# A change to a kernel

A Trainium2 kernel in raw Bass. Each change is traced through the code before it is run; then its result is given, and at the end why.

## The inputs

From the reference program:

~~~python
D_MODEL = 1024
BATCH = 1
SEQ = 512
DEPTH = 1
GRID_W = 64
CTX_LEN = 256
D_MIX = D_MODEL
SSD_WIDTH = D_MIX // 2
SSD_HEADDIM = 64
SSD_HEADS = SSD_WIDTH // SSD_HEADDIM
SSD_GROUPS = 2
HEADS_PER_GROUP = SSD_HEADS // SSD_GROUPS
SSD_STATE = 128
SSD_CONV = 3
SSD_CHUNK = 128
XBC_WIDTH = SSD_WIDTH + 2 * SSD_GROUPS * SSD_STATE
FNET_WIDTH = D_MIX // 4
FNET_GROUPS = 4
FNET_GDIM = FNET_WIDTH // FNET_GROUPS
POOL_WINDOWS = (2, 4, 8, 16)
POOL_WIDTH = D_MIX // 4
POOL_GDIM = POOL_WIDTH // len(POOL_WINDOWS)
D_FF = 256 * ((8 * D_MODEL // 3 + 255) // 256)
FFN_CONV = 3
OFF_Z = 0
OFF_XBC = OFF_Z + SSD_WIDTH
OFF_DT = OFF_XBC + XBC_WIDTH
OFF_FNET = OFF_DT + 2 * SSD_HEADS
OFF_POOL = OFF_FNET + FNET_WIDTH
N_IN = OFF_POOL + POOL_WIDTH
ALPHA = (2.0 * DEPTH) ** 0.25
BETA = (8.0 * DEPTH) ** -0.25
EPS = 1e-6
DEPTH_2 = 2
BLOCK = 128
WINDOW = 128
ROPE_BASE = 10000.0
N_MOD = 6
D_FF_2 = 4 * D_MODEL
A_HEADS = 4
A_HEAD_DIM = D_MODEL // 8
A_GATES = 4 * A_HEADS
def setup_inputs(seed=0):
    out = dict(first_inputs(seed))
    for name, value in second_inputs(seed + 1).items():
        if name != "x":
            out[name + "_2"] = value
    return out
def setup_inputs(seed=0):
    import zlib
    import numpy as np
    out = dict(_drawn_inputs(seed))
    spreads = {}
    factors = {'ctx': 8.0,
     'c_ctx': 8.0,
     'b_ada': 3.841,
     'ssd_conv_b': 8.0,
     'ssd_d': 8.0,
     'ssd_norm_w': 4.563,
     'pool_scale': 7.954,
     'ffn_conv_b': 8.0,
     'norm1_g_2': 3.568,
     'mlstm_norm_g_2': 8.0,
     'swa_q_norm_g_2': 8.0,
     'swa_k_norm_g_2': 8.0,
     'swa_sink_2': 8.0,
     'c_q_norm_g_2': 8.0,
     'c_k_norm_g_2': 8.0}
    for name, (base, spread) in spreads.items():
        noise = np.random.default_rng([zlib.crc32(name.encode()), seed]).standard_normal(out[name].shape)
        drawn = base * np.exp(spread * noise) if base else spread * noise
        out[name] = __import__('jax').numpy.asarray(drawn.astype(out[name].dtype))
    for name, factor in factors.items():
        out[name] = (out[name] * factor).astype(out[name].dtype)
    return out
~~~

## The kernel

This version passes the check below. Parts that the changes do not touch are left out, as marked.

~~~python
from contextlib import ExitStack
from itertools import zip_longest
import numpy as np
import concourse.bass as bass
from concourse import mybir
F32 = mybir.dt.float32
F32R = mybir.dt.float32r
ALU = mybir.AluOpType
ACT = mybir.ActivationFunctionType
AX_X = mybir.AxisListType.X
P = 128
D = 1024
KT = D // P
LAT, CTX = 512, 256
TOK = LAT + CTX
CH = 128
NLAT, NCTX = LAT // CH, CTX // CH
NCH = NLAT + NCTX
BOTH = [(0, LAT), (LAT, CTX)]
ONLY_LAT = [(0, LAT)]
# ... lines 21 to 49 left out
    for n, half in ((ROT32, 32), (ROT64, 64)):
# ... lines 51 to 66 left out
    pos = np.arange(LAT)
# ... lines 68 to 83 left out
        self.sem, self.base = sem, 0
    def at(self, n):
        return self.base + n
    def close(self, n):
        self.base += n
class Order:
    def __init__(self, sem):
        self.sem, self.n = sem, 0
# ... lines 92 to 97 left out
def program(nc, w, out):
    ctx = ExitStack()
    with ctx:
        def sb(name, shape, scope=None, dtype=F32):
            return (scope or ctx).enter_context(nc.sbuf_tensor(name, shape, dtype))
# ... lines 103 to 106 left out
        xT = sb("xT", [P, KT, TOK])
# ... lines 108 to 121 left out
        ps = ctx.enter_context(nc.psum_tensor("ps", [P, 8, 512], F32))
        mixer, stage = ctx.enter_context(ExitStack()), ctx.enter_context(ExitStack())
        def own_memory(name):
            return sb("big" + name, [P, 24576], stage)
        hT, big = sb("hT0", [P, KT, TOK], mixer), own_memory("0")
        ident, ones, blk64 = mats[:, IDENT, :], mats[:, ONES, :], mats[:, BLK64, :]
# ... lines 128 to 131 left out
        mm_done = ctx.enter_context(nc.semaphore("mm_done"))
        loaded = tally("loaded")
        stored = tally("stored")
        mm_free = tally("mm_free")
        mm_free_v = tally("mm_free_v")
# ... lines 137 to 140 left out
        S = {}
        def named(*names):
            for n in names:
                if n not in S:
                    S[n] = tally(n)
            return {n: S[n] for n in names}
        stream = []
        signals = [0]
# ... lines 149 to 157 left out
        W = {}
# ... lines 159 to 166 left out
        DOWN_GROUPS = [(6 * g, min(6, FT - 6 * g)) for g in range(4)]
# ... lines 168 to 262 left out
        def turns(eng, count, period, body, peel=0):
# ... lines 264 to 275 left out
        def at(i, period, j):
            return j if i is None else i * period + j
# ... lines 278 to 298 left out
        def transpose_close(groups):
            tr_ready.close(len(groups))
            tr_free_v.close((len(groups) + 1) // 2)
            tr_free_a.close(len(groups) // 2)
# ... lines 303 to 421 left out
            def close(self):
                for names, n in ((("sum", "mean", "spread_m"), len(self.ranges) * self.centre),
                                 (("centered",), len(self.tiles) * self.centre),
                                 (("sq", "sq_used", "scaled", "out"), len(self.tiles)),
                                 (("std", "recip", "spread"), len(self.ranges)),
                                 (("hi", "lo"), len(self.tiles) * (self.split is not None))):
                    for name in names:
                        self.N[name].close(n)
# ... lines 430 to 457 left out
            def close(self):
                N["hi"].close(len(self.tiles))
                for name in ("lo", "lo_v"):
                    N[name].close(len(self.tiles) // 2)
# ... lines 462 to 467 left out
        def turn_wait(eng, t, v, i, per_turn):
            eng.wait_ge(t.sem, t.at(v) if i is None else i * per_turn + t.at(v))
        def ada_slab(pe, which, n, a, i=None, slabs=0, per_turn=0):
# ... lines 471 to 516 left out
                def _(sp):
                    load_slabs(sp, done[0] + NS)
                @block.tensor
                def _(pe):
                    def slab(i, j):
                        ada_slab(pe, which, slab0 + j, j, i, NS, NS)
                        if j or i is not None:
                            ada_tiles(pe, j - 1, i, NS)
                    turns(pe, count, NS, slab, 1)
                    ada_tiles(pe, count - 1)
                @block.scalar
                def _(act):
                    turns(act, count, NS, lambda i, j: ada_take(act, slab0 + j, j, i, NS, NS), 1)
                @block.vector
                def _(dve):
                    ada_finish(dve, lay, 0, count, bias_col, gain_cols)
            ada_close(count)
        def tile_of(buf, t, n, t0=0, width=None):
# ... lines 535 to 540 left out
        def units_stage(slab0, units, norm, narrow, bias_rows, cleared=(), ada=None,
# ... lines 542 to 589 left out
            with nc.Block() as block:
                @block.sync
                def _(sp):
                    if narrow is not None:
                        sp.dma_start(wnarrow[:, :, :], narrow.rearrange("(k p) n -> p k n", p=P))\
                          .then_inc(loaded.sem, 16)
                    load_slabs(sp, done[0] + NS)
                @block.tensor
                def _(pe):
# ... lines 599 to 609 left out
                    for r in range(2):
# ... lines 611 to 613 left out
                        for k in range(KT):
                            for u in mine:
# ... lines 616 to 620 left out
                                if k == KT - 1:
                                    ins.then_inc(mm_done, 1)
# ... lines 623 to 625 left out
                    for u, (n, x) in enumerate(flat):
# ... lines 627 to 639 left out
                        for k in range(KT):
                            if x[0] == "tile":
                                _, m, t0, nt, _, _ = x
                                ins = pe.matmul(ps[:, u % 4, 0:nt], slab[:, k, m * P:(m + 1) * P],
                                                hT[:, k, t0:t0 + nt], start=(k == 0), stop=(k == KT - 1))
                            else:
                                _, c, c0, nt, _, _ = x
                                ins = pe.matmul(ps[:, u % 4, 0:nt], hT[:, k, c * CH:(c + 1) * CH],
                                                slab[:, k, c0:c0 + nt], start=(k == 0), stop=(k == KT - 1))
                        ins.then_inc(mm_done, 1)
# ... lines 650 to 676 left out
                def _(pool):
                    for view, value in cleared:
                        pool.memset(view, value).then_inc(S["cleared"].sem, 1)
                @block.scalar
                def _(act):
# ... lines 682 to 686 left out
                    for u, (n, x) in enumerate(flat):
# ... lines 688 to 690 left out
                        act.wait_ge(mm_done, signals[slab_of(n)] + m + 1)
                        act.activation(x[4], ps[:, u % 4, 0:x[3]] if len(x[4].shape) == 2 else
                                       ps[:, u % 4, 0:x[3]].rearrange("p (h d) -> p h d", d=x[4].shape[2]),
                                       ACT.Copy, scale=x[5] or 1.0).then_inc(mm_free.sem, 1)
# ... lines 695 to 709 left out
            S["cleared"].close(len(cleared))
            if narrow is not None:
                loaded.close(16)
                S["narrow"].close(1)
# ... lines 714 to 720 stand in the diff
            history = []
            prev_w = None
            for items, reps in segments:
                seg = {"items": [], "reps": reps, "half0": half, "ns": len(items),
                       "sig": signals[items[0][1] + len(items)] - signals[items[0][1]]}
                kinds0 = dict(kinds)
                for it in items:
                    if it[0] == "ada":
                        seg["items"].append({"ada": it[1:]})
                        continue
# ... lines 731 to 740 stand in the diff
                    prev_w = x
                    seg["items"].append(x)
                seg["halves"] = half - seg["half0"]
                seg["kinds"] = {k: kinds[k] - kinds0[k] for k in kinds}
# ... lines 745 to 750 left out
                if reps > 1:
                    n_u = sum(len(x["units"]) for x in seg["items"] if "n" in x)
                    assert n_u % w_units == 0
                    history = history + [(k, v + seg["kinds"][k] * (reps - 1)) for k, v in history[-n_u:]]
                    prev_w = dict(prev_w, n=prev_w["n"] + seg["ns"] * (reps - 1))
# ... lines 756 to 764 left out
            def next_w(s, seg, pos, i):
# ... lines 766 to 768 left out
                first = next(x for x in seg["items"] if "n" in x)
                if i is not None:
                    return first, i + 1, seg
                if s + 1 < len(segs):
                    nxt = segs[s + 1]
                    return next(x for x in nxt["items"] if "n" in x), (None if nxt["reps"] == 1 else 0), nxt
                return None
# ... lines 776 to 787 stand in the diff
                def low(pool, x, i, seg, m):
                    turn_wait(pool, SW["w_hi"], x["half"] + m + 1, i, seg["halves"])
                    pool.tensor_tensor(w_lo[m][:, 0:x["kt"], :],
                                       ring[:, x["n"] % NS, 0:x["kt"], m * P:(m + 1) * P],
# ... lines 792 to 800 stand in the diff
                @block.tensor
                def _(pe):
                    norm.pe(pe)
                    def body(s, seg, i):
                        late = []
                        for x in seg["items"]:
                            if "ada" in x:
                                n, which, a = x["ada"]
                                ada_slab(pe, which, n, a, i, seg["ns"], seg["adas"])
                                late.append(a)
                                if len(late) > 2:
# ... lines 812 to 817 stand in the diff
                                if r == 0:
                                    turn_wait(pe, SW["w_lo"], x["half"] + m + 1, i, seg["halves"])
                                if un["reuses"] is not None:
                                    k_, v = un["reuses"]
                                    turn_wait(pe, F[k_], v + 1, i, seg["kinds"][k_])
                                for k in range(x["kt"]):
# ... lines 824 to 826 left out
                                    o = ps[:, un["bank"], 0:nt]
                                    pe.matmul(o, w_hi[m][:, k, :], h, start=(k == 0), stop=False)
                                    pe.matmul(o, w_hi[m][:, k, :], l, start=False, stop=False)
                                    ins = pe.matmul(o, w_lo[m][:, k, :], h, start=False, stop=(k == x["kt"] - 1))
# ... lines 831 to 836 stand in the diff
                        after_of["pe"](pe)
                @block.scalar
                def _(act):
                    x = next(x for x in segs[0]["items"] if "n" in x)
# ... lines 841 to 843 left out
                    def body(s, seg, i):
                        for pos, x in enumerate(seg["items"]):
# ... lines 846 to 848 left out
                            nxt = next_w(s, seg, pos, i)
                            for m in range(2):
                                if nxt is not None:
                                    high(act, *nxt, m)
# ... lines 853 to 858 stand in the diff
                @block.gpsimd
                def _(pool):
                    x = next(x for x in segs[0]["items"] if "n" in x)
                    for m in range(2):
# ... lines 863 to 899 left out
        COL = {}
# ... lines 901 to 926 left out
        COL["swa_q"] = sum(x.shape[0] for x in col_rows)
        COL["swa_k"] = COL["swa_q"] + 1
        n_rows = COL["swa_k"] + 1
        assert n_rows <= 768
# ... lines 931 to 937 stand in the diff
        for g in range(n_lots):
            n = min(P, n_rows - g * P)
            groups.append(([row_in[0:n, g, :]], cols[:, g * P:g * P + n]))
        for k in range(KT):
# ... lines 942 to 944 left out
        with nc.Block() as block:
            @block.sync
            def _(sp):
                n_loads = 0
                def load(dst, src):
                    nonlocal n_loads
                    sp.dma_start(dst, src).then_inc(loaded.sem, 16)
# ... lines 952 to 974 left out
            def _(dve):
                dve.wait_ge(loaded.sem, loaded.at(16 * n_small[0]))
                v_order.step(dve, dve.tensor_copy(d_in.rearrange("p (h q) -> p h q", h=2),
                                                  small[0:4, 0:2].unsqueeze(2).to_broadcast([4, 2, 64])))
                transpose_out(dve, groups, 0)
            @block.tensor
            def _(pe):
                pe.wait_ge(loaded.sem, loaded.at(16 * n_small[0]))
                pe.wait_ge(v_order.sem, 1)
                transpose_pe(pe, groups)
            @block.scalar
            def _(act):
                act.wait_ge(loaded.sem, loaded.at(16 * n_small[0]))
                a = rows[:, A_ROW:A_ROW + 16]
                a_order.step(act, act.activation(a, a, ACT.Exp))
                act.activation(a, a, ACT.Copy, scale=-1.0)
                transpose_out(act, groups, 1)
# ... lines 992 to 996 left out
            def _(dve):
                dve.memset(sil[:, :, :, :], 0.0).then_inc(S["cleared"].sem, 1)
            @block.scalar
            def _(act):
                act.wait_ge(S["cleared"].sem, S["cleared"].at(1))
                for n, (a, b) in enumerate((("c", "c_ctx"), ("c2", "c_ctx2"))):
                    act.activation(sil[:, n, :, 0], cols[:, COL[a]:COL[a] + 8], ACT.Silu)
                    act.activation(sil[:, n, :, 1], cols[:, COL[b]:COL[b] + 8], ACT.Silu)
# ... lines 1005 to 1025 left out
        units = []
# ... lines 1027 to 1094 left out
            def _(act):
                act.wait_ge(v_order.sem, dve_abs[0])
                act.activation(t_a, t_a, ACT.Exp, scale=-1.0).then_inc(S["exp_ln"].sem, 1)
                act.wait_ge(v_order.sem, dve_abs[1])
                act.activation(t_c, t_b, ACT.Ln).then_inc(S["exp_ln"].sem, 1)
# ... lines 1100 to 1104 left out
        seg = tmp[:, 3072:4096].rearrange("p (b h n) -> p b h n", b=2, h=4)
# ... lines 1106 to 1111 left out
        groups = []
# ... lines 1113 to 1118 left out
            def _(pe):
                transpose_pe(pe, groups)
            @block.vector
            def _(dve):
                transpose_out(dve, groups, 0)
            @block.scalar
            def _(act):
                transpose_out(act, groups, 1)
# ... lines 1127 to 1143 left out
            def _(dve):
                dve.wait_ge(S["cs"].sem, S["cs"].at(1))
                v_order.step(dve, dve.tensor_scalar(neg_cs, ps[:, 0, 0:n16], -1.0, None, ALU.mult))
                dve.tensor_tensor(decay, ps[:, 1, 0:n16], neg_cs, ALU.add).then_inc(S["log_decay"].sem, 1)
                dve.memset(tmp[:, 1024:2048], 0.0)
            @block.scalar
            def _(act):
                act.wait_ge(S["log_decay"].sem, S["log_decay"].at(1))
                act.activation(e_tot, ps[:, 1, 0:n16], ACT.Exp)
                act.activation(decay, decay, ACT.Exp)
                for q in range(2):
                    act.wait_ge(S["cb"].sem, S["cb"].at(4 * (q + 1)))
                    act.activation(tmp[:, q * 512:(q + 1) * 512], ps[:, 2 + q, :], ACT.Copy)
# ... lines 1157 to 1165 left out
        R = named("xdt", "bc", "seg", "lmat", "erow", "m", "cdec", "y", "y_out", "ds", "state")
        sig = lambda ins, n: ins.then_inc(R[n].sem, 1)
        wait = lambda eng, n, v: eng.wait_ge(R[n].sem, R[n].at(v))
# ... lines 1169 to 1299 left out
        R = named("zero", "silu", "y", "sq", "var", "std", "w12", "w12_out", "ftok", "ftok_out", "dft", "pooled", "pool")
        with nc.Block() as block:
            @block.gpsimd
            def _(pool):
                sig(pool.memset(small[:, :], 0.0), "zero")
                sig(pool.memset(sums, 0.0), "zero")
# ... lines 1306 to 1318 left out
            def _(act):
# ... lines 1320 to 1329 left out
                for t in range(2):
# ... lines 1331 to 1338 left out
                    act.activation(hT[:, 4 + t, 0:LAT], ps[:, 5, :], ACT.Copy).then_inc(mm_free.sem, 1)
# ... lines 1340 to 1348 left out
            def _(pe):
                for t in range(4):
                    wait(pe, "sq", t + 1)
                    sig(pe.matmul(ps[:, t // 2, :], ones, squares[:, t % 3, :], start=(t % 2 == 0),
                                  stop=(t % 2 == 1)), "var")
                pe.wait_ge(loaded.sem, loaded.at(16 * 11))
# ... lines 1355 to 1378 left out
            def _(dve):
# ... lines 1380 to 1385 left out
                dve.wait_ge(loaded.sem, loaded.at(16 * 11))
# ... lines 1387 to 1417 left out
        def add_gated(gate):
            lay = cur[0]
            def take(t, r, bank):
# ... lines 1421 to 1424 left out
            return take
        def alpha_x(dve):
            for k in range(KT):
                v_order.step(dve, dve.tensor_scalar(xT[:, k, 0:LAT], xT[:, k, 0:LAT], ALPHA, None, ALU.mult))
# ... lines 1429 to 1435 stand in the diff
                    return [sb(f"{name}_{what}_{p}", [P, tiles, n], scope, F32R) for p in ("hi", "lo")]
# ... lines 1437 to 1449 stand in the diff
        def ffn_parts(what, tiles, n):
            return [sb(f"ffn_{what}_{p}", [P, tiles, n], ffn, F32R) for p in ("hi", "lo")]
        h_parts = ffn_parts("h", KT, LAT)
        NW, SLOTS = 3, 12
        w_hi, w_lo = zip(*(ffn_parts(f"w{b}", KT, P) for b in range(NW)))
# ... lines 1455 to 1457 left out
        norm = modulated(1, True, xT, None, ONLY_LAT, (*h_parts, sums), post)
        R = named("alpha", "centre", "conv", "gelu", "prod", "a_hi", "a_lo", "drained")
# ... lines 1460 to 1464 left out
        w_units = [u for u in ffn_units if u[0] != "ada"]
# ... lines 1466 to 1483 left out
        wait = lambda eng, n, v: eng.wait_ge(R[n].sem, R[n].at(v))
        with nc.Block() as block:
            @block.sync
            def _(sp):
                load_slabs(sp, done[0] + NS)
            @block.tensor
            def _(pe):
# ... lines 1491 to 1493 left out
                first = ups[0:2]
                for k in range(KT):
                    norm.ready(pe, 0, k)
                    for v, (_, n, m, kt, _, _) in enumerate(first):
                        if k == 0:
                            pe.wait_ge(SW["w_lo"].sem, SW["w_lo"].at(v + 1))
# ... lines 1500 to 1503 left out
                        if k == KT - 1:
                            ins.then_inc(mm_done, 1)
                for u in ffn_units:
# ... lines 1507 to 1512 left out
                    kind, n, m, kt = u[0:4]
                    i = index_of[u]
                    pe.wait_ge(SW["w_lo"].sem, SW["w_lo"].at(i + 1))
                    if kind == "up":
                        v = up_no[u]
                        bank, hi, lo, k0 = v % 4, h_parts[0], h_parts[1], 0
                        if v >= 4:
                            wait(pe, "conv", v - 3)
                    else:
                        d, g = down_no[u], u[4]
                        bank, hi, lo, k0 = down_bank(d), a_hi, a_lo, DOWN_GROUPS[g][0] % SLOTS
# ... lines 1524 to 1536 left out
                    ins.then_inc(mm_done, 1)
# ... lines 1538 to 1540 left out
            def _(act):
# ... lines 1542 to 1546 left out
                                   ACT.Copy).then_inc(SW["w_hi"].sem, 1)
# ... lines 1548 to 1551 left out
                for u in ffn_units:
# ... lines 1553 to 1574 left out
                    if j is not None:
                        for m in range(2):
                            t = 2 * j + m
                            wait(act, "prod", t + 1)
                            if t >= SLOTS:
                                act.wait_ge(mm_done, group_end[t // 6 - 2])
                            sig(act.activation(a_hi[:, t % SLOTS, :], sum_tile(j, 0, m), ACT.Copy), "a_hi")
            @block.gpsimd
            def _(pool):
                def low(i):
                    _, n, m, kt = w_units[i][0:4]
                    pool.wait_ge(SW["w_hi"].sem, SW["w_hi"].at(i + 1))
                    pool.tensor_tensor(w_lo[i % NW][:, 0:kt, :], ring[:, n % NS, 0:kt, m * P:(m + 1) * P],
                                       w_hi[i % NW][:, 0:kt, :].bitcast(F32), ALU.subtract)\
                        .then_inc(SW["w_lo"].sem, 1)
# ... lines 1590 to 1609 left out
            def _(dve):
# ... lines 1611 to 1616 left out
                for u in w_units:
                    if u[0] == "down":
                        dve.wait_ge(mm_done, end_of(u))
# ... lines 1620 to 1626 left out
                    j, half = u[4], u[5]
                    v_at, first = v_order.n, up_no[u] - 1
                    for tap_no, tap in enumerate(TAPS):
                        dy, dx = tap // 3 - 1, tap % 3 - 1
                        y0, y1, x0, x1 = max(0, -dy), GRID_H - max(0, dy), max(0, -dx), GRID_W - max(0, dx)
                        for m in range(2):
                            tile = FT * half + 2 * j + m
                            o = on_grid(sum_tile(j, half, m))[:, y0:y1, x0:x1]
                            if tap_no == 0:
                                wait(dve, "centre", first + m + 1)
# ... lines 1637 to 1656 left out
        hT, big = sb("hT1", [P, KT, TOK], mixer), own_memory("1")
        post = post_norm("ln2_g", "ln2_b")
        def mlp_stage(layer, ranges):
            with ExitStack() as scope:
# ... lines 1661 to 1664 left out
                w_parts = list(zip(parts("w0", KT, P), parts("w1", KT, P)))
                norm = modulated(1, False, xT, None, ranges, (*h_parts, sb(f"h{layer}", [P, 4, LAT], scope)))
                mlp(layer, ranges, norm, h_parts, m_parts, w_parts)
        def mlp(layer, ranges, norm, h_parts, m_parts, w_parts):
            (h_hi, h_lo), (m_hi, m_lo) = h_parts, m_parts
            n_r = len(ranges)
            R = named("m_hi", "m_lo")
            gated = add_gated(40)
            first = W[f"mlp_{layer}"]
            n_u, per_q = 2 * n_r, 8 * n_r
            relus = [squares[:, b, :] for b in range(3)] + [rstd[:, 0:LAT]]
# ... lines 1676 to 1683 stand in the diff
                def high(dve, i, m):
# ... lines 1685 to 1703 stand in the diff
                    hooks["k"] = lambda pe, i, k, r: norm.ready(pe, r, k)
                return relu, hooks
            def back(q, j):
                def take(i, m, r, bank, un):
                    if q:
# ... lines 1709 to 1715 stand in the diff
                items, last_w2 = [], n
                for j in range(4):
                    take, hooks = hidden(q, j, last_w2)
                    items.append(("w", n, KT, (h_hi, h_lo, 0), ranges, "act", take, hooks))
# ... lines 1720 to 1724 left out
                for j in range(4):
                    take, hooks = back(q, j)
# ... lines 1727 to 1732 left out
            segments = [segments[0], (segments[1][0], 2), segments[3]]
            after = None
            if layer == 0:
                after = lambda dve: ada_finish(dve, 2, 0, 24, COL["b_ada2_1"], (COL["norm1_1"], COL["norm2_1"]))
# ... lines 1737 to 1742 left out
        def head_norms(jobs, load=None):
# ... lines 1744 to 1746 left out
            with nc.Block() as block:
                @block.sync
                def _(sp):
                    if load is not None:
                        load(sp)
                @block.tensor
                def _(pe):
                    for u, (src, n, _, hd_mat, hd) in enumerate(jobs):
                        pe.wait_ge(R["sq"].sem, R["sq"].at(u + 1))
                        if u >= 4:
                            pe.wait_ge(R["std"].sem, R["std"].at(u - 3))
                        pe.matmul(ps[:, u % 4, 0:n], hd_mat, squares[:, u % 3, 0:n], start=True, stop=True)\
                          .then_inc(R["var"].sem, 1)
                @block.scalar
                def _(act):
# ... lines 1762 to 1768 left out
                    for u, (src, n, _, _, _) in enumerate(jobs):
                        if u >= 3:
                            act.wait_ge(R["var"].sem, R["var"].at(u - 2))
                        act.activation(squares[:, u % 3, 0:n], src, ACT.Square).then_inc(R["sq"].sem, 1)
# ... lines 1773 to 1776 left out
                def _(dve):
                    for u, (src, n, gain, _, _) in enumerate(jobs):
                        t = temps[u % 2][:, 0:n]
                        dve.wait_ge(R["std"].sem, R["std"].at(u + 1))
                        v_order.step(dve, dve.reciprocal(t, t))
                        v_order.mark(dve.scalar_tensor_tensor(src, src, gain, t, ALU.mult, ALU.mult))
# ... lines 1783 to 1788 left out
                def _(pe):
                    for u, t in enumerate(tiles):
                        if u >= 4:
                            pe.wait_ge(R["sin"].sem, R["sin"].at(u - 3))
                        pe.matmul(ps[:, u % 4, :], mats[:, rot, :], t, start=True, stop=True)\
                          .then_inc(R["rot"].sem, 1)
                @block.vector
                def _(dve):
                    for u, t in enumerate(tiles):
                        dve.wait_ge(R["rot"].sem, R["rot"].at(u + 1))
                        v_order.step(dve, dve.tensor_tensor(t, t, cos, ALU.mult))
                        ins = dve.tensor_tensor(squares[:, u % 3, :], ps[:, u % 4, :], sin, ALU.mult)
                        ins.then_inc(R["sin"].sem, 1)
                        dve.wait_ge(R["sin"].sem, R["sin"].at(u + 1))
                        v_order.step(dve, dve.tensor_tensor(t, t, squares[:, u % 3, :], ALU.add))
            for n in R:
                R[n].close(len(tiles))
        def attention(jobs, scale, bufs, side=()):
# ... lines 1807 to 1809 left out
            wait = lambda eng, n, v: eng.wait_ge(R[n].sem, R[n].at(v))
# ... lines 1811 to 1814 left out
                def _(pool):
                    for dst, factor in side:
                        pool.tensor_tensor(dst, dst, factor, ALU.mult)
# ... lines 1818 to 1881 left out
                        sig(dve.tensor_scalar(sc[:, b, 0:width], sc[:, b, 0:width], den, None, ALU.mult), "norm")
# ... lines 1883 to 1921 left out
        def band_attention(qb, kb, vb, out_t, sc, pt, bands, tops, nsink, dens, side):
# ... lines 1923 to 1952 left out
            with nc.Block() as block:
                @block.gpsimd
                def _(pool):
                    g_order.step(pool, pool.memset(bands, 0.0))
                    pool.tensor_copy(bands[:, PREV * CH:(PREV + 1) * CH], mats[:, M_PREV, :])
                    sig(pool.tensor_copy(bands[:, NEXT * CH:(NEXT + 1) * CH], mats[:, M_NEXT, :]), "bands")
                    for dst, factor in side:
                        pool.tensor_tensor(dst, dst, factor, ALU.mult)
# ... lines 1961 to 2015 left out
                def _(dve):
# ... lines 2017 to 2034 left out
                    def norm(p):
# ... lines 2036 to 2043 left out
                    def take(p):
# ... lines 2045 to 2058 left out
                def _(act):
# ... lines 2060 to 2066 left out
                    def take(p):
# ... lines 2068 to 2082 left out
                        take(p)
                        if p >= 1:
                            give(p - 1)
                    give(n_p - 1)
            for n, v in (("bands", 1), ("nsink", 1), ("edge", len(edges)), ("qk", n_p), ("top", 2 * n_p), ("exp", 2 * n_p), ("den", 2 * n_p),
# ... lines 2088 to 2110 stand in the diff
            assert used[0] <= 24576
            return big[:, used[0] - n:used[0]].rearrange(pattern, **kw)
        used = [0]
        qa = part(4 * TOK, "p (t n) -> p t n", t=4)
        ka = part(4 * TOK, "p (t n) -> p t n", t=4)
# ... lines 2116 to 2122 left out
        units = []
# ... lines 2124 to 2165 left out
            def _(act):
                act.wait_ge(v_order.sem, dve_abs[0])
                act.activation(t_a, t_a, ACT.Exp, scale=-1.0).then_inc(S["exp_ln"].sem, 1)
                act.wait_ge(v_order.sem, dve_abs[1])
                act.activation(t_c, t_b, ACT.Ln).then_inc(S["exp_ln"].sem, 1)
        S["exp_ln"].close(2)
        groups = []
# ... lines 2173 to 2180 left out
            def _(pe):
                transpose_pe(pe, groups)
            @block.vector
            def _(dve):
                transpose_out(dve, groups, 0)
            @block.scalar
            def _(act):
                transpose_out(act, groups, 1)
# ... lines 2189 to 2193 left out
        kinds = raw.rearrange("p (d k) n -> p d k n", k=2)
# ... lines 2195 to 2214 left out
        R = named("plain", "b_rows", "rows", "turned", "rp", "w_sum", "w_all")
        sig = lambda ins, n: ins.then_inc(R[n].sem, 1)
        wait = lambda eng, n, v: eng.wait_ge(R[n].sem, R[n].at(v))
        with nc.Block() as block:
            @block.gpsimd
            def _(pool):
                g_order.step(pool, pool.memset(keep, 1.0))
                pool.memset(by_c(keep)[:, 0, :, 0:1], 0.0)
                pool.memset(by_c(keep)[:, 1, :, CH - 1:CH], 0.0)
                pool.memset(m_in, 0.0)
                sig(pool.memset(shift, 0.0), "plain")
                for st in c_state:
                    pool.memset(st, 0.0)
# ... lines 2228 to 2276 left out
            def _(act):
                wait(act, "w_sum", 1)
                act.activation(em, ps[:, 0, N4:2 * N4], ACT.Exp, scale=-1.0)
                act.activation(carry, ps[:, 0, 2 * N4:3 * N4], ACT.Exp)
                act.activation(w_all, w_all, ACT.Exp)
        for n in R:
            R[n].close(1)
        R = named("bc", "cols", "seg", "p_exp", "p", "m", "qs", "kw", "mem", "h", "iw", "rd", "masked")
# ... lines 2285 to 2415 left out
        R = named("sq", "ssq", "std", "scaled", "turned", "out_a", "out_v")
# ... lines 2417 to 2453 left out
            def _(pe):
                for c in range(NCH):
                    wait(pe, "scaled", c + 1)
                    for h in range(4):
                        b, o = bank_of(2 * h + int(c >= NLAT))
                        o += (c - (NLAT if c >= NLAT else 0)) * CH
                        ins = pe.transpose(ps[:, b, o:o + CH], h_tok[:, c, h, :], ident)
                sig(ins, "turned")
# ... lines 2462 to 2476 left out
            def _(pe):
                for r, (t0, n) in enumerate(BOTH):
                    ins = pe.matmul(ps[:, r, 0:n], mats[:, SWAP, :], kb[:, 0, t0:t0 + n], start=True, stop=True)
                ins.then_inc(S["swapped"].sem, 1)
            @block.vector
            def _(dve):
                dve.wait_ge(S["swapped"].sem, S["swapped"].at(1))
                for r, (t0, n) in enumerate(BOTH):
                    dve.tensor_copy(kb[:, 1, t0:t0 + n], ps[:, r, 0:n])
# ... lines 2486 to 2496 left out
        hT, big = sb("hT2", [P, KT, TOK], mixer), own_memory("2")
# ... lines 2498 to 2505 left out
        units = [[("tile", m, 0, LAT, qc[:, 2 * s + m, :], None) for m in range(2)] for s in range(4)]
# ... lines 2507 to 2510 left out
            def _(sp):
                sp.dma_start(tabs, w["const_tables"][T_CC:T_CC + 2].rearrange("t p n -> p t n"))\
                  .then_inc(loaded.sem, 16)
                sp.wait_ge(loaded.sem, loaded.at(16))
# ... lines 2515 to 2535 left out
        groups = [([xT[:, k, c * CH:(c + 1) * CH] for k in range(4 * q, 4 * q + 4)],
                   y_out[:, c, q * 512:(q + 1) * 512]) for c in range(NLAT) for q in range(2)]
        with nc.Block() as block:
            @block.tensor
            def _(pe):
                transpose_pe(pe, groups)
            @block.vector
            def _(dve):
                transpose_out(dve, groups, 0)
            @block.scalar
            def _(act):
                transpose_out(act, groups, 1)
            @block.sync
            def _(sp):
                for c in range(NLAT):
                    sp.wait_ge(tr_free_v.sem, tr_free_v.at(c + 1))
                    sp.wait_ge(tr_free_a.sem, tr_free_a.at(c + 1))
                    sp.dma_start(out[0, c * CH:(c + 1) * CH, :], y_out[:, c, :]).then_inc(stored.sem, 16)
                sp.wait_ge(stored.sem, stored.at(16 * NLAT))
# ... lines 2555 to 2575 left out
~~~

## The check

Each version is built for the chip and then run in the instruction-level simulator with its race detector on. The run must end, and the outputs must be finite and agree with the reference within bounds. A version can fail by a data race, a semaphore race, a deadlock, NaN or inf, wrong values, a read of memory that it has not written, or a refusal by the build. The simulator fills memory that was never written with NaN and refuses most reads of bytes that still belong to an earlier tile.

## Change 1, to the kernel above

~~~diff
--- before.py
+++ after.py
@@ -714,7 +714,9 @@
         SW = named("w_hi", "w_lo")
         def val(x, i, per):
             return x if i is None else i * per + x
-        def split_stage(w_parts, segments, norm, after=None, w_units=4, after_of={}, until=0):
+        def unit_order(n_r, first):
+            return [(m, r) for r in range(n_r) for m in range(2)] if first else [(m, r) for m in range(2) for r in range(n_r)]
+        def split_stage(w_parts, segments, norm, after=None, w_units=4, after_of={}, until=0, on_sync=None):
             w_hi, w_lo = w_parts
             F = {"act": mm_free, "dve": mm_free_v}
             segs, half, unit, kinds = [], 0, 0, {"act": 0, "dve": 0}
@@ -731,10 +733,10 @@
                     x = dict(zip(("n", "kt", "rhs", "ranges", "eng", "take", "hooks"), it[1:]))
                     x["half"], x["prev"], x["units"] = half, prev_w, []
                     half += 2
-                    for m in range(2):
-                        for r in range(len(x["ranges"])):
+                    x["first"] = prev_w is None
+                    for pos, (m, r) in enumerate(unit_order(len(x["ranges"]), x["first"])):
                             u = len(history)
-                            x["units"].append({"m": m, "r": r, "bank": u % w_units, "idx": kinds[x["eng"]],
+                            x["units"].append({"m": m, "r": r, "pos": pos, "bank": u % w_units, "idx": kinds[x["eng"]],
                                                "reuses": history[u - w_units] if u >= w_units else None})
                             history.append((x["eng"], kinds[x["eng"]]))
                             kinds[x["eng"]] += 1
@@ -776,12 +778,14 @@
             with nc.Block() as block:
                 @block.sync
                 def _(sp):
+                    if on_sync is not None:
+                        on_sync(sp)
                     load_slabs(sp, done[0] + NS)
                 def high(act, x, i, seg, m):
                     if m == 0:
                         wait_slab(act, x["n"], i, seg["ns"])
                     if x["prev"] is not None:
-                        v = signals[x["prev"]["n"]] + (m + 1) * len(x["prev"]["ranges"])
+                        v = signals[x["prev"]["n"]] + 1 + max(un["pos"] for un in x["prev"]["units"] if un["m"] == m)
                         act.wait_ge(mm_done, val(v, i, seg["sig"]))
                     act.activation(w_hi[m][:, 0:x["kt"], :], ring[:, x["n"] % NS, 0:x["kt"], m * P:(m + 1) * P],
                                    ACT.Copy).then_inc(SW["w_hi"].sem, 1)
@@ -792,9 +796,10 @@
                                        w_hi[m][:, 0:x["kt"], :].bitcast(F32), ALU.subtract)\
                         .then_inc(SW["w_lo"].sem, 1)
                 def takes(eng, name, x, i, seg, m):
-                    for un in x["units"]:
-                        if un["m"] == m and x["eng"] == name:
-                            v = signals[x["n"]] + m * len(x["ranges"]) + un["r"] + 1
+                    n_r = len(x["ranges"])
+                    for un in x["units"][m * n_r:(m + 1) * n_r]:
+                        if x["eng"] == name:
+                            v = signals[x["n"]] + un["pos"] + 1
                             eng.wait_ge(mm_done, val(v, i, seg["sig"]))
                             bank = ps[:, un["bank"], 0:x["ranges"][un["r"]][1]]
                             x["take"](i, m, un["r"], bank, un).then_inc(F[name].sem, 1)
@@ -812,6 +817,21 @@
                                     ada_tiles(pe, late.pop(0), i, seg["adas"])
                                 continue
                             H, L, k0 = x["rhs"]
+                            if x["first"]:
+                                for m in range(2):
+                                    turn_wait(pe, SW["w_lo"], x["half"] + m + 1, i, seg["halves"])
+                                for r, (t0, nt) in enumerate(x["ranges"]):
+                                    for k in range(x["kt"]):
+                                        x["hooks"]["k"](pe, i, k, r)
+                                        h, l = H[:, k0 + k, t0:t0 + nt], L[:, k0 + k, t0:t0 + nt]
+                                        for un in x["units"][2 * r:2 * r + 2]:
+                                            o, m = ps[:, un["bank"], 0:nt], un["m"]
+                                            pe.matmul(o, w_hi[m][:, k, :], h, start=(k == 0), stop=False)
+                                            pe.matmul(o, w_hi[m][:, k, :], l, start=False, stop=False)
+                                            ins = pe.matmul(o, w_lo[m][:, k, :], h, start=False, stop=(k == x["kt"] - 1))
+                                            if k == x["kt"] - 1:
+                                                ins.then_inc(mm_done, 1)
+                                continue
                             for un in x["units"]:
                                 m, r = un["m"], un["r"]
                                 t0, nt = x["ranges"][r]
@@ -831,6 +851,8 @@
                                 ins.then_inc(mm_done, 1)
                                 while late:
                                     ada_tiles(pe, late.pop(0), i, seg["adas"])
+                            if "pe_after" in x["hooks"]:
+                                x["hooks"]["pe_after"](pe)
                         assert not late
                     run(pe, body)
                     if "pe" in after_of:
@@ -853,6 +875,8 @@
                                 if "act_half" in x["hooks"]:
                                     x["hooks"]["act_half"](act, i, m)
                                 takes(act, "act", x, i, seg, m)
+                            if "act_after" in x["hooks"]:
+                                x["hooks"]["act_after"](act)
                     run(act, body)
                     if "act" in after_of:
                         after_of["act"](act)
@@ -931,7 +955,6 @@
         n_lots = (n_rows + P - 1) // P
         tok_in = big[:, 0:NCH * D].rearrange("p (c d) -> p c d", c=NCH)
         row_in = big[:, NCH * D:NCH * D + 768].rearrange("p (g f) -> p g f", f=P)
-        ctx2_in = big[:, 8192:8192 + NCTX * D].rearrange("p (c d) -> p c d", c=NCTX)
         d_in = big[0:4, 12288:12288 + P]
         DT_B, A_ROW, GATE_B, SINK = 0, 16, 32, 48
         groups = []
@@ -1429,7 +1452,7 @@
         def post_norm(g, b):
             return Norm(True, ONLY_LAT, xT, xT, lambda k, r: cols[:, COL[g] + k:COL[g] + k + 1],
                         lambda k, r: cols[:, COL[b] + k:COL[b] + k + 1], sems=FIRST_NORM)
-        def output_projection(name, ranges, more=None):
+        def output_projection(name, ranges, more=None, second_ctx=False):
             stage.close()
             with ExitStack() as scope:
                 def parts(what, tiles, n):
@@ -1437,13 +1460,37 @@
                 h_parts = parts("h", KT, sum(r[1] for r in ranges))
                 w_parts = list(zip(parts("w0", KT, P), parts("w1", KT, P)))
                 halves, gated = Halves(ranges, *h_parts, more), add_gated(16)
+                R = named("ctx_turned", "ctx_out")
+                ctx_in = sb("second_ctx", [P, NCTX, D], scope) if second_ctx else None
+                ctx_tiles = [range(0, 3), range(3, 6), range(6, KT)]
+                def load_ctx(sp):
+                    sp.dma_start(ctx_in[:, :, :], w["ctx_2"][0].rearrange("(c p) d -> p c d", p=P)).then_inc(loaded.sem, 16)
+                def turn_ctx(pe, lot):
+                    pe.wait_ge(loaded.sem, loaded.at(16))
+                    for k in ctx_tiles[lot]:
+                        if k >= 4:
+                            pe.wait_ge(R["ctx_out"].sem, R["ctx_out"].at(k - 3))
+                        for c in range(NCTX):
+                            ins = pe.transpose(ps[:, 4 + k % 4, c * P:(c + 1) * P], ctx_in[:, c, k * P:(k + 1) * P], ident)
+                        ins.then_inc(R["ctx_turned"].sem, 1)
+                def take_ctx(act, lot):
+                    for k in ctx_tiles[lot]:
+                        act.wait_ge(R["ctx_turned"].sem, R["ctx_turned"].at(k + 1))
+                        act.activation(xT[:, k, LAT:TOK], ps[:, 4 + k % 4, 0:CTX], ACT.Copy).then_inc(R["ctx_out"].sem, 1)
                 items = []
                 for j in range(4):
                     hooks = {"k": lambda pe, i, k, r: halves.ready(pe, r, k)} if j == 0 else {}
+                    if second_ctx and j:
+                        hooks["pe_after"] = lambda pe, j=j: turn_ctx(pe, j - 1)
+                        hooks["act_after"] = lambda act, j=j: take_ctx(act, j - 1)
                     items.append(("w", W[name] + j, KT, (*h_parts, 0), ranges, "dve",
                                   lambda i, m, r, bank, un, j=j: gated(2 * j + m, r, bank), hooks))
-                split_stage(w_parts, [(items, 1)], halves)
-        output_projection("out", ONLY_LAT, alpha_x)
+                split_stage(w_parts, [(items, 1)], halves, on_sync=load_ctx if second_ctx else None)
+                if second_ctx:
+                    loaded.close(16)
+                    for t in R.values():
+                        t.close(KT)
+        output_projection("out", ONLY_LAT, alpha_x, True)
         post = post_norm("ln1_g", "ln1_b")
         mixer.close()
         ffn = ExitStack()
@@ -1676,8 +1723,9 @@
             v_at = v_order.n
             ada_first[0] = 0
             def hidden(q, j, last_w2):
+                order_ = unit_order(n_r, q == 0 and j == 0)
                 def relu(i, m, r, bank, un):
-                    u = q * per_q + j * n_u + m * n_r + r
+                    u = q * per_q + j * n_u + un["pos"]
                     if u >= 4:
                         turn_wait(nc.scalar, R["m_lo"], u - 3, i, per_q)
                     return nc.scalar.activation(relus[u % 4][:, 0:ranges[r][1]], bank, ACT.Relu)
@@ -1685,19 +1733,23 @@
                     if q and j == 0 and m == 0:
                         v = signals[last_w2]
                         dve.wait_ge(mm_done, val(v, i, signals[last_w2] - signals[last_w2 - (8 if layer else 12)]))
-                    for r, (t0, nt) in enumerate(ranges):
-                        u = q * per_q + j * n_u + m * n_r + r
+                    for pos in range(m * n_r, (m + 1) * n_r):
+                        tile, r = order_[pos]
+                        t0, nt = ranges[r]
+                        u = q * per_q + j * n_u + pos
                         sq = relus[u % 4][:, 0:nt]
                         turn_wait(dve, mm_free, u + 1, i, per_q)
                         dve.tensor_tensor(sq, sq, sq, ALU.mult).then_inc(v_order.sem, 1)
                         dve.wait_ge(v_order.sem, val(v_at + u + 1, i, per_q))
-                        dve.tensor_copy(m_hi[:, 2 * j + m, t0:t0 + nt], sq).then_inc(R["m_hi"].sem, 1)
+                        dve.tensor_copy(m_hi[:, 2 * j + tile, t0:t0 + nt], sq).then_inc(R["m_hi"].sem, 1)
                 def low(pool, i, m):
-                    for r, (t0, nt) in enumerate(ranges):
-                        u = q * per_q + j * n_u + m * n_r + r
+                    for pos in range(m * n_r, (m + 1) * n_r):
+                        tile, r = order_[pos]
+                        t0, nt = ranges[r]
+                        u = q * per_q + j * n_u + pos
                         turn_wait(pool, R["m_hi"], u + 1, i, per_q)
-                        pool.tensor_tensor(m_lo[:, 2 * j + m, t0:t0 + nt], relus[u % 4][:, 0:nt],
-                                           m_hi[:, 2 * j + m, t0:t0 + nt].bitcast(F32), ALU.subtract)\
+                        pool.tensor_tensor(m_lo[:, 2 * j + tile, t0:t0 + nt], relus[u % 4][:, 0:nt],
+                                           m_hi[:, 2 * j + tile, t0:t0 + nt].bitcast(F32), ALU.subtract)\
                             .then_inc(R["m_lo"].sem, 1)
                 hooks = {"dve_half": high, "pool_half": low}
                 if q == 0 and j == 0:
@@ -1709,7 +1761,7 @@
                         turn_wait(nc.vector, mm_free_v, un["idx"] - per_q + 1, i, per_q)
                     return gated(2 * j + m, r, bank)
                 def operand(pe, i, k, r):
-                    turn_wait(pe, R["m_lo"], q * per_q + k * n_r + r + 1, i, per_q)
+                    turn_wait(pe, R["m_lo"], q * per_q + (r * 2 + k if q == 0 and k < 2 else k * n_r + r) + 1, i, per_q)
                 return take, ({"k": operand} if j == 0 else {})
             segments, n, ada_no = [], first, 0
             for q in range(4):
@@ -2088,23 +2140,6 @@
                          ("norm", 2 * n_p), ("turned", 2 * n_p), ("turned_a", n_p), ("turned_v", n_p), ("pv", n_p),
                          ("pv_out", n_p)):
                 R[n].close(v)
-        groups = [([ctx2_in[:, c, k * P:(k + 1) * P] for c in range(NCTX)], xT[:, k, LAT:TOK]) for k in range(KT)]
-        with nc.Block() as block:
-            @block.sync
-            def _(sp):
-                sp.dma_start(ctx2_in, w["ctx_2"][0].rearrange("(c p) d -> p c d", p=P)).then_inc(loaded.sem, 16)
-            @block.tensor
-            def _(pe):
-                pe.wait_ge(loaded.sem, loaded.at(16))
-                transpose_pe(pe, groups)
-            @block.vector
-            def _(dve):
-                transpose_out(dve, groups, 0)
-            @block.scalar
-            def _(act):
-                transpose_out(act, groups, 1)
-        loaded.close(16)
-        transpose_close(groups)
         cur[0] = 1
         def part(n, pattern, **kw):
             used[0] += n
~~~

### Trace

1. The hunks in order.
- `unit_order`, plus `on_sync=None` on `split_stage`: units of the first weight item run range-major.
- The unit table gains `x["first"]` and `"pos"`; banks and `idx` follow the new order.
- `on_sync(sp)` runs ahead of `load_slabs`; `high` waits on mm_done by largest `pos`.
- `takes` picks units by slice and waits by `pos`.
- PE gets a first-item path with k outside units; `pe_after` and `act_after` hooks are new.
- `ctx2_in` is removed from `big`.
- `output_projection` gains `second_ctx`: buffer `second_ctx` [128, 2, 1024] fp32, banks 4 to 7, semaphores `ctx_turned` and `ctx_out`, destination `xT[:, k, LAT:TOK]`.
- `hidden` and `operand` in `mlp` index by position.
- The old block that loaded and transposed ctx_2 is removed.

2. Can the moved context load deadlock? `turn_ctx` runs after items 1, 2, 3 with k = 0..2, 3..5, 6..7. On PE, k=4 waits `ctx_out` 1 and k=5 waits 2. ACT reaches lot 0 in `act_after` of item 1, having already issued `high` for item 2, so PE can proceed through item 2. In lot 2, k=6 waits 3 and k=7 waits 4; the count reaches 6 after lot 1. ACT in item 3 has no next weight. Nothing circles.

3. Are banks 4 to 7 free there? With the default `w_units=4`, the projection writes `ps[:, un["bank"], ...]` in banks 0 to 3. Bank 4 is first reused at k=4, behind `ctx_out` 1, which is the ACT read of k=0. The transposes increment `ctx_turned`, not mm_done, so `signals` stay true. PE writes and ACT reads meet only through these counts.

4. Who writes `ctx_in` before it is read, and are its operands legal? `load_ctx` adds 16 to `loaded`, and PE waits `loaded.at(16)`. The transpose output is fp32 in PSUM from fp32 SBUF, and ACT moves it to SBUF. The new 8 KiB takes space after `stage.close()` freed the 96 KiB `big`. Split operands cost 32 KiB and 16 KiB, so no limit is near.

5. Is the xT context region still needed when it is overwritten? The first layer from here on shows `ONLY_LAT` in `post_norm`, `modulated(1, True, xT, None, ONLY_LAT, ...)` and `alpha_x`'s `0:LAT`. DVE updates columns 0 to 511 while ACT writes 512 to 767, disjoint bytes. The removed block's `loaded.close(16)` now sits after the projection, and `transpose_close(groups)` leaves with its increments.

6. The first item on PE. For two ranges the order is (m,r) = (0,0), (1,0), (0,1), (1,1), at positions 0 to 3 and banks 0 to 3. PE waits for both `w_lo` halves, then for r=0 accumulates `x["units"][0:2]` in banks 0 and 1, then `[2:4]` in banks 2 and 3. Each group opens with start in its own bank, so no group clears another's bits. mm_done rises in position order. No reuse wait is needed for u below 4. Both callers printed with a first item give it hook "k". Late ada entries skipped by `continue` are drained by a later item.

7. The next item's `high`. With prev = first item, m=0 has positions 0 and 2, so the wait is signals + 3; m=1 has 1 and 3, so signals + 4. These are the last reads of each `w_hi[m]`. For other items the maximum is n_r - 1 and 2*n_r - 1, the old values. This holds.

8. The mlp's indices. `relu` uses `un["pos"]`; `high` and `low` visit the same positions and take `tile, r = order_[pos]`. Thus position 1 squares unit (1,0) into `m_hi[:, 2 * j + 1, ...]`. `operand` for q=0, k<2 waits `r*2+k+1`: k=0, r=1 gives 3, and position 2 is (0,1). For n_r=1 this reduces to k+1. The mlp's front half follows the order.

9. Now the consumer in `output_projection`. `takes` slices `x["units"][m * n_r:(m + 1) * n_r]`, then calls the unchanged `x["take"](i, m, un["r"], bank, un)`. Here m is the half index, no longer necessarily the tile. The projection's callback is `lambda i, m, r, bank, un, j=j: gated(2 * j + m, r, bank)`, which ignores `un["m"]`. With n_r=1 the slices are units (0,0) and (1,0), so half equals tile, and the "out" call is safe.

10. With n_r=2, half 0 holds (0,0) and (1,0), and both are passed m=0, r=0. Bank 0 is right for tile 0; bank 1 holds tile 1 but is also added to tile 0's latent columns. Half 1 holds (0,1) and (1,1), both passed m=1, r=1, so banks 2 and 3 go to tile 1's context columns. Tile 0's context and tile 1's latent columns get nothing.

11. Is `output_projection` ever given two ranges? Its later calls are in left-out lines. The printed code still points there: `h_parts` is sized by `sum(r[1] for r in ranges)`, the second program's first layer computes `qa` over `4 * TOK`, and its `h_tok` is transposed for all c in `range(NCH)`, context included. The `hidden` edit also only matters when n_r is 2. A layer that carries context through mixer and mlp would project it too.

12. Which symptom comes first? The takes for positions 0 and 1 are consecutive DVE instructions that both read and write `xT[:, 0, 0:LAT]`. Between them stands only `eng.wait_ge(mm_done, ...)`, which PE raises; it says nothing of the first DVE write. The Trainium skill's Vector page states that the drain does not make a same-engine read-after-write safe without a semaphore. `add_gated`'s body is left out, but `back` supplies `turn_wait(nc.vector, mm_free_v, un["idx"] - per_q + 1, ...)` outside it when q > 0, just where the same xT tile is accumulated again. So that ordering is added by the caller, and the projection's lambda adds none.

13. Weighing. The context move closes on its counts and the mlp renumbering agrees with itself. The projection's first item, with both ranges, updates one tile twice back to back on DVE with nothing ordering the two, then leaves wrong sums. The unordered pair is met during the run, before outputs are compared, so a data race is forecast, with wrong values as the second possibility. The doubt is the unseen call with two ranges and the unseen body of `add_gated`.

Verdict before the run: it fails with a data race (chance of passing: 10 in 100).

### Result

The version failed with a data race.

~~~text
RaceCondition: Single-core race (core 0)
READ(xT) without proper synchronization with prior op WRITE(xT) which is DVE instruction #1327, but this READ is only synchronized with DVE instructions through #1325.
Prior Instruction I-11407 : DVE TensorScalarPtr wait:S[mm_done]>=207 out=[dt.float32@xT_set:[[6144, 128], [1, 512]]] in=[dt.float32@ps_set:[[4096, 128], [1, 512]], dt.float32@mods_set+128:[[288, 128], [1, 1]], dt.float32@xT_set:[[6144, 128], [1, 512]]] op0=AluOpType.mult reverse0=False op1=AluOpType.add reverse1=False apply_transpose=False is_tensor_scalar_addr=False is_scalar_tensor_tensor=True is_tensor_tensor_scan=False negate_second_output=False  update:S[mm_free_v]++1
Current Instruction I-11409 : DVE TensorScalarPtr wait:S[mm_done]>=208 out=[dt.float32@xT_set:[[6144, 128], [1, 512]]] in=[dt.float32@ps_set+512:[[4096, 128], [1, 512]], dt.float32@mods_set+128:[[288, 128], [1, 1]], dt.float32@xT_set:[[6144, 128], [1, 512]]] op0=AluOpType.mult reverse0=False op1=AluOpType.add reverse1=False apply_transpose=False is_tensor_scalar_addr=False is_scalar_tensor_tensor=True is_tensor_tensor_scan=False negate_second_output=False  update:S[mm_free_v]++1
~~~

## Trying a fix

Steps 9, 10 and 12 found it: I-11407 and I-11409, waiting mm_done 207 and 208, take banks 0 and 1 (ps_set+512) into the same 512 xT columns. A repair must supply the unit's own tile; the projection's lambda is the printed place that still uses the half.

~~~diff
--- before.py
+++ after.py
@@ -1485,5 +1485,5 @@
                         hooks["act_after"] = lambda act, j=j: take_ctx(act, j - 1)
                     items.append(("w", W[name] + j, KT, (*h_parts, 0), ranges, "dve",
-                                  lambda i, m, r, bank, un, j=j: gated(2 * j + m, r, bank), hooks))
+                                  lambda i, m, r, bank, un, j=j: gated(2 * j + un["m"], r, bank), hooks))
                 split_stage(w_parts, [(items, 1)], halves, on_sync=load_ctx if second_ctx else None)
                 if second_ctx:
~~~

With `un["m"]` the four takes of the first item reach tile 0 and tile 1 latent, then tile 0 and tile 1 context: disjoint bytes, each from its own bank, so neither race nor wrong sum remains. For every other item, `un["m"]` equals `m`, so `back` needs no edit. No count or space changes. The remaining risk is a second fault behind the first, in the mlp's two-range order or left-out lines, and it weighs little. Chance of passing: 90 in 100.

The patched version passed the check.

The pass confirms that the unit's own tile removes the pair; the patched version was not run on a chip. It cures the fault, adds no wait and gives up no part of the change. The cause calls the lambda "the printed place that still uses the half", but `back` also passes `gated(2 * j + m, r, bank)`; its items are not first, so half and tile agree there. The call in `takes` could be mended instead.

## Why change 1 failed

The rule is the Trainium skill's, on its Vector page: DVE's drain does not make a same-engine read-after-write safe without a semaphore. Before the change, the test `un["m"] == m` in `takes` kept half and tile equal, so each take of an item updated its own tile and range, and no two of them met on the same columns.

A chip would be harmed: even in perfect order, one tile's product goes into another tile and some columns get none (not run).

The trace in hindsight. Steps 9, 10 and 12 decided it and hold: a half index passed as the tile, then two takes of one tile with only mm_done waits between them. Step 11 inferred the two-range call from printed sizes because the call is left out, and step 12 went without the body of `add_gated`; the result bears both out. The wrong sums forecast as the second possibility were not shown by the failing run, which stopped at the race; they follow from the same argument, and the patched version passes the comparison.

To carry over. When a loop is regrouped so that its index counts positions or halves instead of tiles, check every callback still given that index, with the largest number of ranges, and see whether two Vector read-modify-writes now meet on the same bytes with no wait that orders the second after the first.
